# A change to a kernel

A Trainium2 kernel in Tile. Each change is traced through the code before it is run; then its result is given, and at the end why.

## The inputs

From the reference program:

~~~python
D_MODEL = 1024
BATCH = 1
SEQ = 1024
DEPTH = 2
NORM_EPS = 1e-5
N_EVEN = (DEPTH + 1) // 2
N_ODD = DEPTH // 2
POOL_WINDOWS = (2, 4, 8, 16)
N_POOL_GROUPS = len(POOL_WINDOWS)
POOL_WIDTH = D_MODEL
POOL_GC = POOL_WIDTH // N_POOL_GROUPS
CONV_WIDTH = D_MODEL
CONV_K = 3
EVEN_WIDTH = POOL_WIDTH + CONV_WIDTH
EVEN_IN = POOL_WIDTH + 3 * CONV_WIDTH + EVEN_WIDTH
HEAD_DIM = 64
N_HEADS = D_MODEL // HEAD_DIM
N_KV_HEADS = 2
GROUP = N_HEADS // N_KV_HEADS
ATTN_WIDTH = N_HEADS * HEAD_DIM
KV_WIDTH = N_KV_HEADS * HEAD_DIM
ODD_IN = ATTN_WIDTH + 2 * KV_WIDTH + ATTN_WIDTH
WINDOW = 128
Q_BLOCK = 128
ROPE_THETA = 500000.0
ROT_DIMS = HEAD_DIM // 4
kernel_name = "hybrid_pool_shortconv_swa_sink_trunk"
_first_inputs = setup_inputs
~~~

The reference program's inputs, by name, type and shape:

~~~text
x: float32 [1, 1024, 1024]
positions: int32 [1, 1024]
norm_g: float32 [2, 1024]
w_in_even: float32 [1, 1024, 6144]
w_pool: float32 [1, 4, 256, 256]
pool_scale: float32 [1, 1024]
conv_w: float32 [1, 3, 1024]
w_out_even: float32 [1, 2048, 1024]
w_in_odd: float32 [1, 1024, 2304]
b_in_odd: float32 [1, 2304]
attn_sinks: float32 [1, 16]
w_out_odd: float32 [1, 1024, 1024]
b_out_odd: float32 [1, 1024]
final_norm_g: float32 [1024]
~~~

## The kernel

This version passes the check below. Parts that the changes do not touch are left out, as marked.

~~~python
import contextlib
from fractions import Fraction
import concourse.bass as bass
import concourse.tile as tile
from concourse import mybir
from concourse.masks import make_identity
from concourse._compat import with_exitstack
F32 = mybir.dt.float32
F32R = mybir.dt.float32r
BF16 = mybir.dt.bfloat16
I32 = mybir.dt.int32
AF = mybir.ActivationFunctionType
ALU = mybir.AluOpType
AX = mybir.AxisListType
PSUM = bass.MemoryType.PSUM
P = 128
D = 1024
S = 1024
KT = D // P
NB = S // P
HALF = 512
WINDOWS = (2, 4, 8, 16)
HD = 64
NH = 16
EPS = 1e-5
NEG = -3.0e38
INV_FREQ = (1.0, 0.1939227432012558, 0.03760603070259094, 0.007292664609849453,
            0.0014142135623842478, 0.00027424818836152554, 5.3182957344688475e-05,
            1.0313385246263351e-05)
WARM = 8
W_BUFS = 9
QT_BUFS = 6
T3_BUFS = 14
LEAD = 3
AHEAD = 6
AHEAD1 = 9
WO_FIRST = [(0, 0), (1, 0), (0, 1), (1, 1)]
WO_PLAN = {(1, 0, 0): [(0, 2)], (1, 0, 2): [(1, 2)], (1, 0, 4): [(0, 3)], (1, 0, 6): [(1, 3)]}
STEPS = (1, 3, 4, 6)
PI_DIGITS = "3.14159265358979323846264338327950288419716939937510582097494459230781640628620899"
C_G1, C_G2, C_PS, C_W0, C_W1, C_W2, C_BZ, C_BO, C_BQ = (8 * i for i in range(9))
NCOL = 72
def _turn_pieces(n, bits):
    rest = 1 / (2 * Fraction(PI_DIGITS))
    step = Fraction(1, 2) ** (bits + 2)
    out = []
    for _ in range(n):
        q = round(rest / step)
        out.append(float(q * step))
        rest -= q * step
        step /= 2 ** bits
    return out
def _sin_cos_coeffs():
    pi = Fraction(PI_DIGITS)
    s, c, fact = [], [], Fraction(1)
    for n in range(0, 16):
        if n:
            fact *= n
        t = pi ** n / fact * (-1) ** (n // 2)
        (s if n % 2 else c).append(float(t))
    return s[:7], c[:8]
@with_exitstack
def trunk(ctx, tc, x, xT, g1, pos, cols, w_in, w_pool, w_out, w_l1, b_kv, sinks, w_o, g_fin, out):
    nc = tc.nc
    mm, tr = nc.tensor.matmul, nc.tensor.transpose
    act = nc.scalar.activation
    tt, stt, ts = nc.vector.tensor_tensor, nc.vector.scalar_tensor_tensor, nc.vector.tensor_scalar
    ptt = nc.gpsimd.tensor_tensor
    const = ctx.enter_context(tc.tile_pool(name="const", bufs=1))
    h1_dram = tc.dram_tile([2, D // 32, HALF, 32], F32, name="h1_dram")
    c_dram = tc.dram_tile([AHEAD, 2, P, HALF], F32, name="c_dram")
    o_dram = tc.dram_tile([16, 2, P, HALF], F32, name="o_dram")
    c1_dram = tc.dram_tile([AHEAD1, 2, P, HALF], F32, name="c1_dram")
    q_dram = tc.dram_tile([2, HD, NH, S], F32, name="q_dram")
    z_dram = tc.dram_tile([KT, P, S], F32, name="z_dram")
    pools = {}
    turn = [0]
    def psA(name=None):
        if "l1" in pools:
            return psB()
        turn[0] += 1
        return pools["ps"].tile([P, HALF], F32, name=name or ("psA", "psD")[turn[0] % 2], bufs=2)
    def psB(dtype=F32):
        return pools["ps"].tile([P, HALF], dtype, name="psB", bufs=4)
    colt = const.tile([P, NCOL], F32, name="colt")
    ident = const.tile([P, P], F32, name="ident")
    make_identity(nc, ident)
    identr = const.tile([P, P], F32R, name="identr")
    nc.vector.tensor_copy(out=identr, in_=ident)
    ones = const.tile([P, P], F32, name="ones")
    nc.gpsimd.memset(ones, 1.0)
    onesr = const.tile([P, P], F32R, name="onesr")
    nc.vector.tensor_copy(out=onesr, in_=ones)
    warm = const.tile([P, 1], F32, name="warm")
    act(out=warm, in_=ones[:, 0:1], func=AF.Silu)
    umask = const.tile([P, 1, P], I32, name="umask")
    nc.gpsimd.memset(umask, 1)
    nc.gpsimd.affine_select(out=umask[:, 0, :], in_=umask[:, 0, :], pattern=[[1, P]],
                            compare_op=ALU.is_gt, fill=0.0, base=0, channel_multiplier=-1)
    cinv = const.tile([P, 16], F32, name="cinv")
    for i in range(16):
        nc.gpsimd.memset(cinv[:, i:i + 1], 1.0 / (i + 1))
    rcol0 = const.tile([P, NB], F32, name="rcol0")
    rcol1 = const.tile([P, NB], F32, name="rcol1")
    def col(base, i):
        return colt[:, base + i:base + i + 1]
    def rsqrt_mean(pool, out_ap, sums, n, part=None):
        v = pool.tile([P, 8], F32, name="rs_v", bufs=2)[:, :n]
        y = pool.tile([P, 8], F32, name="rs_y", bufs=2)[:, :n]
        a = pool.tile([P, 8], F32, name="rs_a", bufs=2)[:, :n]
        if n == 1:
            h = pool.tile([P, 1], F32, name="rs_h", bufs=2)
            for dst, c in ((v, 1.0), (h, -0.5)):
                ts(out=dst, in0=sums, scalar1=part, scalar2=c / D, op0=ALU.add, op1=ALU.mult)
        else:
            ts(out=v, in0=sums, scalar1=1.0 / D, scalar2=EPS, op0=ALU.mult, op1=ALU.add)
        ts(out=y.bitcast(I32), in0=v.bitcast(I32), scalar1=-0.5, scalar2=float(0x5F3759DF),
           op0=ALU.mult, op1=ALU.add)
        for it in range(3):
            if n == 1:
                stt(out=a, in0=y, scalar=h, in1=y, op0=ALU.mult, op1=ALU.mult)
            else:
                tt(out=a, in0=y, in1=y, op=ALU.mult)
                stt(out=a, in0=a, scalar=-0.5, in1=v, op0=ALU.mult, op1=ALU.mult)
            stt(out=out_ap if it == 2 else y, in0=a, scalar=1.5, in1=y, op0=ALU.add, op1=ALU.mult)
    def diag_r(rcol, s):
        r = rcol[:, 4 * s:4 * s + 4]
        rh = const.tile([P, 4], F32R, name="rh", bufs=2)
        rl = const.tile([P, 4], F32, name="rl", bufs=2)
        nc.vector.tensor_copy(out=rh, in_=r)
        tt(out=rl, in0=r, in1=rh.bitcast(F32), op=ALU.subtract)
        dg = wp.tile([P, 2, 4, P], F32R, name="W")
        for i, v in enumerate((rh.bitcast(F32), rl)):
            tt(out=dg[:, i], in0=ident.unsqueeze(1).to_broadcast([P, 4, P]),
               in1=v.unsqueeze(2).to_broadcast([P, 4, P]), op=ALU.mult)
        return dg
    def spread_r(dg, bank):
        for i in range(2):
            mm(bank, lhsT=onesr, rhs=dg[:, i], start=(i == 0), stop=(i == 1))
        return bank
    def col_sums(acc):
        bank = psB()
        for b in range(4):
            mm(bank[:, 2 * b:2 * b + 2], lhsT=acc[:, b * P:(b + 1) * P], rhs=ones[:, 0:2],
               start=True, stop=True)
        return bank[:, 0:8].rearrange("p (b x) -> p b x", x=2)[:, :, 0]
    def split(dst_h, dst_l, src, sub=tt):
        nc.scalar.copy(out=dst_h, in_=src)
        sub(out=dst_l, in0=src, in1=dst_h.bitcast(F32), op=ALU.subtract)
    def mm3(dst, parts):
        n = len(parts)
        for i, (ah, al, bh, bl) in enumerate(parts):
            mm(dst, lhsT=ah, rhs=bh, start=(i == 0), stop=False)
            mm(dst, lhsT=ah, rhs=bl, start=False, stop=False)
            mm(dst, lhsT=al, rhs=bh, start=False, stop=(i == n - 1))
    def hs(s):
        return slice(s * HALF, (s + 1) * HALF)
    cos = const.tile([P, NB, 1, 8], F32, name="cos")
    sin = const.tile([P, NB, 1, 8], F32, name="sin")
    def rope_tables(pr):
        def rt(name, dtype=F32):
            return pr.tile([P, NB, 8], dtype, name=name)
        posi = pr.tile([P, NB], I32, name="posi")
        nc.sync.dma_start(out=posi, in_=pos)
        posf = pr.tile([P, NB, 1], F32, name="posf")
        nc.vector.tensor_copy(out=posf[:, :, 0], in_=posi)
        ang = rt("ang")
        for i, f in enumerate(INV_FREQ):
            ts(out=ang[:, :, i], in0=posf[:, :, 0], scalar1=f, scalar2=None, op0=ALU.mult)
        ah, al = rt("ah", F32R), rt("al")
        nc.vector.tensor_copy(out=ah, in_=ang)
        tt(out=al, in0=ang, in1=ah.bitcast(F32), op=ALU.subtract)
        MAGIC = 1.5 * 2.0 ** 23
        tq, tr_, tf = rt("tq"), rt("tr_"), rt("tf")
        def frac(dst, src):
            ts(out=tr_, in0=src, scalar1=MAGIC, scalar2=None, op0=ALU.add)
            ts(out=tr_, in0=tr_, scalar1=-MAGIC, scalar2=None, op0=ALU.add)
            tt(out=dst, in0=src, in1=tr_, op=ALU.subtract)
        first = True
        pieces = _turn_pieces(5, 12)
        for i, c in enumerate(pieces):
            for a in ((ah.bitcast(F32), al) if i < 4 else (ah.bitcast(F32),)):
                ts(out=tq, in0=a, scalar1=c, scalar2=None, op0=ALU.mult)
                for _ in range(2 if i < 2 else 1):
                    frac(tq, tq)
                if first:
                    nc.vector.tensor_copy(out=tf, in_=tq)
                    first = False
                else:
                    tt(out=tf, in0=tf, in1=tq, op=ALU.add)
        frac(tf, tf)
        f2, sn, cn = rt("f2"), rt("sn"), rt("cn")
        tt(out=f2, in0=tf, in1=tf, op=ALU.mult)
        cs_, cc_ = _sin_cos_coeffs()
        for dst, co in ((sn, cs_), (cn, cc_)):
# ... lines 196 to 198 left out
        stt(out=sn, in0=sn, scalar=cs_[0], in1=tf, op0=ALU.add, op1=ALU.mult)
        ts(out=cn, in0=cn, scalar1=1.0, scalar2=None, op0=ALU.add)
        stt(out=sin[:, :, 0, :], in0=sn, scalar=2.0, in1=cn, op0=ALU.mult, op1=ALU.mult)
        tt(out=sn, in0=sn, in1=sn, op=ALU.mult)
        ts(out=cos[:, :, 0, :], in0=sn, scalar1=-2.0, scalar2=1.0, op0=ALU.mult, op1=ALU.add)
    sink = const.tile([P, NH], F32, name="sink")
    nsink = const.tile([P, NH], F32, name="nsink")
    bkv = const.tile([P, 256], F32, name="bkv")
    def small_loads():
        nc.sync.dma_start(out=bkv, in_=b_kv.to_broadcast([P, 256]))
        nc.sync.dma_start(out=sink, in_=sinks.to_broadcast([P, NH]))
        ts(out=nsink, in0=sink, scalar1=-1.0, scalar2=None, op0=ALU.mult)
    wp = ctx.enter_context(tc.tile_pool(name="wp", bufs=W_BUFS, side="right"))
    p0 = tc.alloc_tile_pool(name="l0", bufs=4, side="right")
    def W(shape, dtype=F32):
        return wp.tile(shape, dtype, name="W")
    def T():
        return p0.tile([P, 16 + S], F32, name="T", bufs=4)
    def t3(dtype=F32):
        return pools["t3"].tile([P, HALF], dtype, name="t3", bufs=pools.get("t3n", T3_BUFS))
    KP = [P, KT, P]
    units = [w_out[m, kh] for s in range(2) for m in range(8) for kh in range(2)]
    raws, done = [], []
    def load_to(n):
        while len(raws) < min(n, len(units)):
            raws.append(W(KP))
            nc.sync.dma_start(out=raws[-1], in_=units[len(raws) - 1])
    def split_to(n):
        load_to(n)
        while len(done) < min(n, len(units)):
            h, lo = W(KP, F32R), W(KP, F32R)
            split(h, lo, raws[len(done)])
            done.append([(h[:, k, :], lo[:, k, :]) for k in range(KT)])
    taken = [0]
    def take(ahead=1):
        i = taken[0]
        taken[0] += 1
        split_to(i + 1 + ahead)
        load_to(i + 3 + ahead)
        return done[i]
    ordered = contextlib.ExitStack()
    def order():
        ordered.enter_context(tc.manual_schedule(
            engines={mybir.EngineType.Activation, mybir.EngineType.DVE, mybir.EngineType.SP}))
    order_ = ("A11", "S2", "S1", "S3", "A12", "A22", "S4")
    class Strassen:
# ... lines 245 to 260 left out
        def load_w(self, i, j):
            self.wraw[i, j] = W(KP)
            nc.sync.dma_start(out=self.wraw[i, j], in_=self.src[self.pairs[i][j]])
        def load_for(self, n):
            if n < len(self.prods):
                i, what = self.prods[n]
                if what == "A11":
                    self.load_w(i, 0)
                if i < self.first and what == "S2":
                    self.load_w(i, 0)
                    self.load_w(i, 1)
# ... lines 272 to 305 left out
        def product(self, dst, i, what, b, start=True):
            self.prepare_to(self.at[i, what] + 1 + self.lead)
            w, x = self.whl[i, what], self.ops[b]
            for k in range(4):
                for n, (hw, hx) in enumerate(((0, 0), (0, 1), (1, 0))):
                    mm(dst, lhsT=w[:, hw, k], rhs=x[hx][:, k], start=start and k + n == 0,
                       stop=k == 3 and n == 2, skip_group_check=not start)
        def go_ahead(self, *steps):
            for st in steps:
                i, what = self.prods[len(self.ahead)]
# ... lines 316 to 326 left out
                for f in st:
                    f()
        def pair(self, i, outs, c11, steps=((),) * 5, after=lambda: None):
            bank, product = self.bank, self.product
            def run(n):
                for f in steps[n]:
                    f()
            if i < self.first:
                p1, c = self.ahead[i, 0], self.ahead[i, 1]
                if i or not self.keep0:
                    p1, c = t3(), t3()
                    for j, t in enumerate((p1, c)):
                        nc.sync.dma_start(out=t, in_=self.ahead[i, j])
                c11(c)
            else:
                p1 = t3()
                b1 = bank()
                product(b1, i, "A11", "B11")
                nc.scalar.copy(out=p1, in_=b1)
            o12, o21, o22 = outs
            u2_ = self.u2(i)
            b2 = bank()
            product(b2, i, "S2", "T2")
            tt(out=u2_, in0=b2, in1=p1, op=ALU.add)
            self.finish_pair()
            run(0)
            b3 = bank()
            product(b3, i, "S1", "T1")
            run(1)
            b2 = bank()
            product(b2, i, "S3", "T3")
            tt(out=p1, in0=b2, in1=u2_, op=ALU.add)
            tt(out=o22, in0=b3, in1=p1, op=ALU.add)
            run(2)
            if i >= self.first:
                product(b1, i, "A12", "B21", False)
                c11(b1)
            b4 = bank()
            product(b4, i, "A22", "T4")
            tt(out=o21, in0=b4, in1=p1, op=ALU.add)
            run(3)
            def rest():
                product(b3, i, "S4", "B22", False)
                tt(out=o12, in0=b3, in1=u2_, op=ALU.add)
                run(4)
                after()
            if self.defer:
                self.rest = rest
            else:
                rest()
        def finish_pair(self):
            if self.rest:
                self.rest, f = None, self.rest
                f()
    def cast(o, src, ks):
        return [lambda k=k: nc.scalar.copy(out=o[0][:, k], in_=src[:, k]) for k in ks]
    def low(o, src, ks):
        return [lambda k=k: tt(out=o[1][:, k], in0=src[:, k], in1=o[0][:, k].bitcast(F32),
                               op=ALU.subtract) for k in ks]
    def combine(out, a, b, op, ks):
        return [lambda k=k: tt(out=out[:, k], in0=a[:, k], in1=b[:, k], op=op) for k in ks]
    HK = (slice(0, 2), slice(2, 4))
    def run(steps):
        for f in steps:
            f()
    ps0 = tc.alloc_tile_pool(name="ps0", bufs=8, space=PSUM)
    bp = tc.alloc_tile_pool(name="bp", bufs=1)
    def bank():
        return ps0.tile([P, HALF], F32, name="b")
    U, Z, CH, BZ = ({} for _ in range(4))
    pairs = []
    def add(d, i, m0, m1):
        d[i] = len(pairs)
        pairs.append((m0, m1))
# ... lines 401 to 409 left out
    st0 = Strassen(w_in, pairs, AHEAD, c_dram, bank,
                   lambda i: pools["t3"].tile([P, 4, P], F32, name="S1", bufs=2) if i else
                   T()[:, 0:HALF].rearrange("p (k c) -> p k c", c=P),
                   lambda i: t3() if i else T()[:, 0:HALF], True)
    ops, pair, go_ahead = st0.ops, st0.pair, st0.go_ahead
    for n in ("T1", "B22", "B21", "T3", "T2", "B11"):
        ops[n] = tuple([bp.tile([P, 4, HALF], F32R, name=f"{n}{'hl'[i]}") for i in range(2)])
    yp = tc.alloc_tile_pool(name="yp", bufs=1)
    xp = tc.alloc_tile_pool(name="xp", bufs=1, side="right")
    Y = {n: yp.tile([P, 4, HALF], F32, name=f"y{n}") for n in ("11", "21", "12", "22")}
    wu = const.tile([P, 128], F32, name="wu")
    nc.vector.memset(wu, 0.0)
    wu = wu.bitcast(BF16)
    def warm_up(n):
        wb = bank()
        for _ in range(n):
            mm(wb[:, 0:256], lhsT=wu[:, 0:P], rhs=wu, start=True, stop=True)
    order()
    ss = const.tile([P, NB], F32, name="ss0")
    xb = {}
    gB = W([P, D])
    def load_x(b):
        xb[b] = T()[:, 0:D] if b < 4 else xp.tile([P, D], F32, name=f"x{b}")
        nc.sync.dma_start(out=xb[b], in_=x[b * P:(b + 1) * P, :])
    def square(b):
        act(out=W([P, D], BF16), in_=xb[b], func=AF.Square, accum_out=ss[:, b:b + 1])
    def normed(b):
        stt(out=xb[b], in0=xb[b], scalar=rcol0[:, b:b + 1], in1=gB, op0=ALU.mult, op1=ALU.mult)
    def turned(b):
        s, bb = divmod(b, 4)
        for kh in range(2):
            bk = bank()
            for i in range(4):
                k = 4 * kh + i
                tr(bk[:, i * P:(i + 1) * P], xb[b][:, k * P:(k + 1) * P], ident)
            (nc.vector.tensor_copy if kh and b < 4 else nc.scalar.copy)(
                out=Y[f"{kh + 1}{s + 1}"][:, :, bb * P:(bb + 1) * P],
                in_=bk.rearrange("p (k c) -> p k c", c=P))
# ... lines 448 to 481 left out
    tp = tc.alloc_tile_pool(name="tp", bufs=1, side="right", reuse_waits="tile")
    ops["T4"] = tuple([tp.tile([P, 4, HALF], F32R, name=f"T4{'hl'[i]}") for i in range(2)])
# ... lines 484 to 494 left out
    pools["t3"] = tc.alloc_tile_pool(name="bt", bufs=1, reuse_waits="tile")
    st0.lead = LEAD
    spilled, last = [], []
    def spill(f, s, t):
        spilled.append(nc.sync.dma_start(out=o_dram[f, s], in_=t))
# ... lines 500 to 502 left out
        dst = sa
# ... lines 504 to 511 left out
        tt(out=src[:, 16:16 + w - 1], in0=src[:, 16:16 + w - 1], in1=cinv[:, 0:w - 1],
           op=ALU.mult)
        tt(out=src[:, 16:16 + w - 1], in0=src[:, 16:16 + w - 1], in1=ua[:, 16:16 + w - 1],
           op=ALU.subtract)
        stt(out=src[:, 16 + w - 1:], in0=src[:, 16 + w - 1:], scalar=1.0 / w,
            in1=ua[:, 16 + w - 1:], op0=ALU.mult, op1=ALU.subtract)
        return src
    def parts(src):
        res = []
        for s in range(2):
            h, lo = t3(F32R), t3(F32R)
            split(h, lo, half(src, s))
            res.append((h, lo))
        return res
    def half(t, s):
        return t[:, 16 + s * HALF:16 + (s + 1) * HALF]
    def silu_(dst, src):
        act(out=dst, in_=src, func=AF.Silu)
    def z_pair(i):
        o = [[t3(), t3()], [t3(), t3()]]
        pair(i, (o[0][1], o[1][0], o[1][1]), lambda b1: silu_(o[0][0], b1))
        for d in range(2):
            for s in range(2):
                if d or s:
                    silu_(o[d][s], o[d][s])
        return o
    def load_mix(g):
        raw = W([P, 2, 256])
        nc.sync.dma_start(out=raw, in_=w_pool[g])
        hl = W([P, 2, 2, 256], F32R)
        split(hl[:, 0], hl[:, 1], raw)
        return hl
    def mix(g, o, pl):
        w = load_mix(g)
        for s in range(2):
            for d in range(2):
                f = 2 * g + d
                dst = bank()
                mm3(dst, [(w[:, 0, c, d * P:(d + 1) * P], w[:, 1, c, d * P:(d + 1) * P],
                           pl[c][s][0], pl[c][s][1]) for c in range(2)])
                stt(out=o[d][s], in0=dst, scalar=col(C_PS, f), in1=o[d][s],
                    op0=ALU.mult, op1=ALU.mult)
                spill(f, s, o[d][s])
    def u_pair(g):
        ua = [T(), T()]
        for t in ua:
            nc.gpsimd.memset(t[:, 0:16], 0.0)
        pair(U[g], (half(ua[0], 1), half(ua[1], 0), half(ua[1], 1)),
             lambda c: nc.scalar.copy(out=half(ua[0], 0), in_=c))
        return [windows(t, WINDOWS[g]) for t in ua]
# ... lines 562 to 566 left out
        tt(out=half(cu, 0), in0=c0, in1=h0, op=ALU.mult)
        tt(out=half(cu, 1), in0=c1, in1=h1_, op=ALU.mult)
        v = T()
        act(out=v[:, 0:S], in_=cu[:, 16:16 + S], func=AF.Copy, scale=col(C_W2, j))
        stt(out=v[:, 0:S], in0=cu[:, 15:15 + S], scalar=col(C_W1, j), in1=v[:, 0:S],
            op0=ALU.mult, op1=ALU.add)
        stt(out=v[:, 0:S], in0=cu[:, 14:14 + S], scalar=col(C_W0, j), in1=v[:, 0:S],
            op0=ALU.mult, op1=ALU.add)
# ... lines 575 to 580 left out
        tt(out=b1_, in0=b1_, in1=v[:, hs(1)], op=ALU.mult)
# ... lines 582 to 589 left out
    def gated(g, src):
        pl = [parts(t) for t in src]
        mix(g, z_pair(Z[g]), pl)
    for g in range(4):
# ... lines 594 to 599 left out
        if g == 0:
            gated(g, src)
            with tc.tile_pool(name="rope", bufs=1) as pr, tc.issue_after(spilled[-1].ins):
# ... lines 603 to 609 left out
    big = ctx.enter_context(tc.tile_pool(name="big", bufs=16, reuse_waits="tile"))
    ps = tc.alloc_tile_pool(name="ps", bufs=4, space=PSUM, reuse_waits="tile")
    pools["ps"] = ps
    def U2(dtype=F32R):
        return big.tile([P, 2, HALF], dtype, name="U")
    late = []
    r0 = tc.alloc_tile_pool(name="r0", bufs=16, reuse_waits="tile")
    def operands(s, raw):
        res = []
        for f in range(0, 16, 2):
            h, lo = U2(), U2()
            for i in range(2):
                t = raw(f + i)
                split(h[:, i, :], lo[:, i, :], t)
                res.append((h[:, i, :], lo[:, i, :]))
            if s == 0 and f == 4:
                split_to(2)
        return res
# ... lines 628 to 630 left out
    for f in range(15):
        raw0[f] = r0.tile([P, HALF], F32, name="r")
# ... lines 633 to 639 left out
    yp = tc.alloc_tile_pool(name="y1", bufs=1, reuse_waits="tile")
    Y = {n: yp.tile([P, 4, HALF], F32, name=f"y{n}") for n in ("11", "21", "12", "22")}
    misc = tc.alloc_tile_pool(name="misc", bufs=1, side="right", reuse_waits="tile")
    bq_ = tc.alloc_tile_pool(name="b1", bufs=1, reuse_waits="tile")
    ops1 = {n: tuple([bq_.tile([P, 4, HALF], F32R, name=f"{n}{'hl'[i]}") for i in range(2)])
            for n in ("B11", "B21")}
    def t2():
        return misc.tile([P, HALF], F32, name="t2", bufs=4)
    def T2():
        return misc.tile([P, HALF], F32, name="T", bufs=4)
    def raw1(f):
        t = misc.tile([P, HALF], F32, name="raw", bufs=6)
        nc.sync.dma_start(out=t, in_=o_dram[f, 1])
        return t
    def put_aside(s, m, h1):
        hT = T2()
        nc.vector.transpose(out=hT, in_=h1.rearrange("p (r j) -> p j r", j=16))
        nc.sync.dma_start(
            out=h1_dram[s, 4 * m:4 * m + 4].rearrange("i (r j) c -> (i r) (j c)", j=16), in_=hT)
    rrow = [None, None]
    def stats1(s, acc):
        rsqrt_mean(const, rcol1[:, 4 * s:4 * s + 4], col_sums(acc), 4)
        rrow[s] = diag_r(rcol1, s)
    def spread1(s):
        dg, rrow[s] = rrow[s], misc.tile([P, HALF], F32, name="rrow", bufs=1)
        nc.scalar.copy(out=rrow[s], in_=spread_r(dg, psB()))
    def normed1(s, y):
        rb = rrow[s].unsqueeze(1).to_broadcast([P, 2, HALF])
        return [lambda k=k: tt(out=y[:, k], in0=y[:, k], in1=rb, op=ALU.mult) for k in HK]
    acc = None
    for s in range(2):
        for m in range(8):
# ... lines 672 to 676 left out
            for kh in range(2):
                w = take()
                for k in range(KT):
                    f = 8 * kh + k
                    mm(dst, lhsT=w[k][0], rhs=oHL[f][0], start=(f == 0), stop=False)
                    mm(dst, lhsT=w[k][0], rhs=oHL[f][1], start=False, stop=False)
                    mm(dst, lhsT=w[k][1], rhs=oHL[f][0], start=False, stop=(f == 15))
            if s == 1:
                y, o = (Y["11"], ops1["B11"]) if m < 4 else (Y["21"], ops1["B21"])
                if m == 0:
                    stats1(0, acc)
# ... lines 688 to 691 left out
                elif m in (3, 6):
                    run(cast(o, y, HK) + low(o, y, HK))
            if s == 0 and m == 7:
                oHL = operands(1, raw1)
            h1 = t2()
# ... lines 697 to 700 left out
            if m == 0:
                acc = misc.tile([P, HALF], F32, name="acc", bufs=2)
                act(out=acc, in_=h1, func=AF.Square)
            else:
                act(out=xin, in_=h1, func=AF.Square)
                tt(out=acc, in0=acc, in1=xin, op=ALU.add)
            put_aside(s, m, hb)
    st1 = Strassen(w_l1, [(8, 9)] + [(2 * i, 2 * i + 1) for i in (0, 1, 2, 3, 5, 6, 7, 8)],
                   AHEAD1, c1_dram, lambda: pools["ps"].tile([P, HALF], F32, name="b"),
                   lambda i: keep.tile([P, 4, P], F32, name="S1", bufs=1), lambda i: t3(), False)
    st1.ops.update(ops1)
    st1.load_for(0)
    st1.load_for(1)
    st1.prepare_to(2)
    ps.release()
    pools["ps"] = ps = tc.alloc_tile_pool(name="ps1", bufs=4, space=PSUM, reuse_waits="tile")
    pools["l1"] = True
    y11, y12, y21, y22 = Y["11"], Y["12"], Y["21"], Y["22"]
    class Tiles:
        def __init__(self):
            self.t = [U2(), U2()]
        def __getitem__(self, ix):
            k = ix[1]
            return self.t[k.start // 2] if isinstance(k, slice) else self.t[k // 2][:, k % 2]
    o1 = st1.ops
    st1.store = nc.scalar.dma_start
    st1.go_ahead([], [lambda: stats1(1, acc)], [lambda: spread1(1)],
                 [lambda: run(normed1(1, y22) + normed1(1, y12))])
    misc.release()
    keep = ctx.enter_context(tc.tile_pool(name="keep", bufs=1, side="right", reuse_waits="tile"))
    kT = keep.tile([P, 4, S], F32R, name="kT")
    vtok = keep.tile([P, NB, P], F32, name="vtok")
    neg = keep.tile([P, 1], F32, name="neg")
    nc.gpsimd.memset(neg, NEG)
    tp = tc.alloc_tile_pool(name="tp1", bufs=1, side="right", reuse_waits="tile")
    for n in ("T2", "T1", "T3", "T4"):
        o1[n] = (Tiles(), Tiles())
    o1["B22"] = tuple([tp.tile([P, 4, HALF], F32R, name=f"B22{'hl'[i]}") for i in range(2)])
    st1.go_ahead(combine(y12, y22, y12, ALU.subtract, HK),
                 cast(o1["T3"], y12, HK) + combine(y11, y12, y11, ALU.add, HK),
                 cast(o1["T2"], y11, HK) + low(o1["T3"], y12, HK),
                 low(o1["T2"], y11, HK),
                 combine(y12, y22, y11, ALU.subtract, HK) + cast(o1["B22"], y22, HK),
                 cast(o1["T1"], y12, HK) + combine(y21, y21, y11, ALU.subtract, HK),
                 cast(o1["T4"], y21, HK) + low(o1["T1"], y12, HK),
                 low(o1["T4"], y21, HK), low(o1["B22"], y22, HK), [], [], [], [], [])
    bq_.release()
    yp.release()
    pools["t3"] = ctx.enter_context(tc.tile_pool(name="t3b", bufs=1, reuse_waits="tile"))
    pools["t3n"] = 14
    st1.lead = LEAD
    p1_ = tc.alloc_tile_pool(name="l1", bufs=2, reuse_waits="tile")
    kvt = {}
    st1.defer = True
    st1.pair(0, [kvt.setdefault(n, t3()) for n in ((0, 1), (1, 0), (1, 1))],
             lambda c: kvt.setdefault((0, 0), c))
    def rotary(x, n, b):
        x1, x2 = x[:, :, 0:8], x[:, :, 8:16]
        c = cos[:, b, :, :].to_broadcast([P, n, 8])
        s_ = sin[:, b, :, :].to_broadcast([P, n, 8])
        t = [p1_.tile([P, n, 8], F32, name=f"rot{i}", bufs=2) for i in range(4)]
        ptt(out=t[0], in0=x1, in1=c, op=ALU.mult)
        ptt(out=t[1], in0=x2, in1=s_, op=ALU.mult)
        ptt(out=t[2], in0=x2, in1=c, op=ALU.mult)
        ptt(out=t[3], in0=x1, in1=s_, op=ALU.mult)
        ptt(out=x1, in0=t[0], in1=t[1], op=ALU.subtract)
        ptt(out=x2, in0=t[2], in1=t[3], op=ALU.add)
    khl = {}
    def kv(b):
        s, bb = divmod(b, 4)
        bank = psB()
        for j in range(2):
            tr(bank[:, j * P:(j + 1) * P], kvt[j, s][:, bb * P:(bb + 1) * P], ident)
        kk = p1_.tile([P, 2, 1, HD], F32, name="kk")
        tt(out=kk.rearrange("p a b d -> p (a b d)"), in0=bank[:, 0:P], in1=bkv[:, 0:P], op=ALU.add)
        tt(out=vtok[:, b, :], in0=bank[:, P:256], in1=bkv[:, P:256], op=ALU.add)
        rotary(kk[:, :, 0, :], 2, b)
        kh = p1_.tile([P, 2, 2, HD], F32R, name="kh", bufs=3)
        kl = p1_.tile([P, 2, 2, HD], F32R, name="kl", bufs=3)
        kd = kk.to_broadcast([P, 2, 2, HD])
        nc.scalar.copy(out=kh, in_=kd)
        tt(out=kl, in0=kd, in1=kh.bitcast(F32), op=ALU.subtract)
        khl[b] = (kh, kl)
    def transpose_k(b):
        kh, kl = khl.pop(b)
        bank = psB(F32R)
        for g in range(2):
            tr(bank[:, 2 * g * P:(2 * g + 1) * P], kh[:, g], identr)
            tr(bank[:, (2 * g + 1) * P:(2 * g + 2) * P], kl[:, g], identr)
        nc.scalar.copy(out=kT[:, :, b * P:(b + 1) * P],
                       in_=bank.rearrange("p (a c) -> p a c", c=P).bitcast(F32))
    tabs = []
    for i, src in enumerate((cos, sin)):
        ex = p1_.tile([P, NB, 8, NH], F32, name="ex")
        nc.gpsimd.tensor_copy(out=ex, in_=src.rearrange("p b o i -> p (b o) i").unsqueeze(3)
                              .to_broadcast([P, NB, 8, NH]))
        tab = p1_.tile([P, S], F32, name=f"tab{i}", bufs=1)
        for s in range(2):
            bk = psB()
            for bb in range(4):
                tr(bk[:, bb * P:(bb + 1) * P], ex[:, 4 * s + bb].rearrange("p i h -> p (i h)"),
                   ident)
            nc.scalar.copy(out=tab[:, hs(s)], in_=bk)
        tabs.append(tab)
    kv_steps = [lambda: kv(0), lambda: kv(1)]
    for b in range(NB):
        if b + 2 < NB:
            kv_steps.append(lambda b=b: kv(b + 2))
        kv_steps.append(lambda b=b: transpose_k(b))
    def between(n=5):
        return [[kv_steps.pop(0)] if kv_steps else [] for _ in range(n)]
    def q_store(t, s, x, biased):
        hi, lo = t3(F32R), t3()
        if biased:
            nc.scalar.copy(out=hi, in_=x)
            tt(out=lo, in0=x, in1=hi.bitcast(F32), op=ALU.subtract)
        else:
            act(out=hi, in_=x, func=AF.Identity, bias=col(C_BQ, t))
            stt(out=lo, in0=x, scalar=col(C_BQ, t), in1=hi.bitcast(F32), op0=ALU.add,
                op1=ALU.subtract)
        for j, o in enumerate((hi.bitcast(F32), lo)):
            (nc.sync if j else nc.scalar).dma_start(out=q_dram[j, 8 * t:8 * t + 8, :, hs(s)].rearrange(
                "i h c -> (i h) c"), in_=o)
    def turn_pair(s, x1, x2):
        c, sn = tabs[0][:, hs(s)], tabs[1][:, hs(s)]
        a, b, d = t3(), t3(), t3()
        stt(out=a, in0=x1, scalar=col(C_BQ, 0), in1=c, op0=ALU.add, op1=ALU.mult)
        stt(out=b, in0=x2, scalar=col(C_BQ, 1), in1=sn, op0=ALU.add, op1=ALU.mult)
        stt(out=d, in0=x2, scalar=col(C_BQ, 1), in1=c, op0=ALU.add, op1=ALU.mult)
        stt(out=x1, in0=x1, scalar=col(C_BQ, 0), in1=sn, op0=ALU.add, op1=ALU.mult)
        tt(out=a, in0=a, in1=b, op=ALU.subtract)
        tt(out=d, in0=d, in1=x1, op=ALU.add)
        q_store(0, s, a, True)
        q_store(1, s, d, True)
    def q_pair(i):
        o = {n: t3() for n in ((0, 1), (1, 0), (1, 1))}
        def done(s):
            if i:
                for j in range(2):
                    q_store(2 * i + j, s, o[j, s], False)
            else:
                kv_steps.insert(2 + 4 * s, lambda: turn_pair(s, o[0, s], o[1, s]))
        steps = between()
        steps[3].append(lambda: done(0))
        st1.pair(1 + i, [o[0, 1], o[1, 0], o[1, 1]], lambda c: o.setdefault((0, 0), c), steps,
                 lambda: done(1))
    for i in range(4):
# ... lines 848 to 851 left out
    pe = ctx.enter_context(tc.tile_pool(name="pe", bufs=2, reuse_waits="tile"))
    woH, woL = [None] * 16, [None] * 16
    wo_raw = {}
    def fetch_wo(n, k2):
        wo_raw[n, k2] = W([P, 2, HALF])
        nc.sync.dma_start(out=wo_raw[n, k2], in_=w_o[n, k2])
    def load_wo(n, k2):
        if (n, k2) not in wo_raw:
            fetch_wo(n, k2)
        raw = wo_raw[n, k2]
        h, lo = U2(), U2()
        split(h, lo, raw)
        for i in range(2):
            woH[8 * n + 2 * k2 + i], woL[8 * n + 2 * k2 + i] = h[:, i], lo[:, i]
    def t4(dtype=F32):
        return t3(dtype).rearrange("p (h c) -> p h c", c=P)
    qTs = {}
    def load_q(b, js):
        if (b, js) not in qTs and b < NB:
            qTs[b, js] = [pe.tile([P, HALF], F32R, name="qT", bufs=QT_BUFS) for _ in range(2)]
            for g, t in enumerate(qTs[b, js]):
                h = 8 * g + 4 * js
                nc.gpsimd.dma_start(out=t.rearrange("p (h c) -> p h c", c=P), in_=q_dram[
                    :, :, h:h + 4, b * P:(b + 1) * P].rearrange("a d h c -> (a d) h c"))
    def queries(b, js):
        load_q(b, js)
        load_q(*((b, 1) if js == 0 else (b + 1, 0)))
        return qTs.pop((b, js))
    pts = {}
    def scores(b, js, qT):
        cols_ = slice(8 * js, 8 * js + 8)
        smax = pe.tile([P, 8], F32, name="smax")
        den = pe.tile([P, 8], F32, name="den")
        res = [pe.tile([P, 4, P], F32, name=f"pt{js}", bufs=2) for _ in range(2)]
        um = umask.to_broadcast([P, 2, P])
        def pair(g, i2):
            bank = psB()
            bv = bank.rearrange("p (h c) -> p h c", c=256)
            at = 4 * g + 2 * i2
            for i in range(2):
                lq = qT[g][:, (2 * i2 + i) * P:(2 * i2 + i + 1) * P]
                lo, dst = (0, bv[:, i, P:256]) if b == 0 else ((b - 1) * P, bv[:, i, :])
                mm(dst, lhsT=lq, rhs=kT[:, 2 * g, lo:(b + 1) * P], start=True, stop=False)
                mm(dst, lhsT=lq, rhs=kT[:, 2 * g + 1, lo:(b + 1) * P], start=False, stop=True)
            if b == 0:
                nc.vector.copy_predicated(out=bv[:, :, P:256], mask=um,
                                          data=neg.unsqueeze(1).to_broadcast([P, 2, P]))
            else:
                nc.vector.copy_predicated(out=bv[:, :, P:256], mask=um, data=bv[:, :, 0:P])
            m = smax[:, at:at + 2]
            nc.vector.tensor_reduce(out=m, in_=bv[:, :, P:256], axis=AX.X, op=ALU.max)
            stt(out=m, in0=m, scalar=-0.125, in1=nsink[:, 8 * js + at:8 * js + at + 2],
                op0=ALU.mult, op1=ALU.min)
            for i in range(2):
                act(
                    out=res[g][:, 2 * i2 + i, :], in_=bv[:, i, P:256], func=AF.Exp, scale=0.125,
                    bias=smax[:, at + i:at + i + 1], accum_out=den[:, at + i:at + i + 1])
        def norm():
            es = pe.tile([P, 8], F32, name="es")
            tt(out=es, in0=sink[:, cols_], in1=smax, op=ALU.add)
            act(out=es, in_=es, func=AF.Exp)
            tt(out=es, in0=den, in1=es, op=ALU.add)
            nc.vector.reciprocal(out=es, in_=es)
            for g in range(2):
                ptt(out=res[g], in0=res[g],
                    in1=es[:, 4 * g:4 * g + 4].unsqueeze(2).to_broadcast([P, 4, P]), op=ALU.mult)
        def last():
            pair(1, 1)
            norm()
        return res, [lambda: pair(0, 0), lambda: pair(0, 1), lambda: pair(1, 0), last]
    z_out = []
    def gates():
        for at_, s_, c in z_out:
            act(out=c, in_=c, func=AF.Silu, bias=col(C_BZ, at_))
        for at_, s_, c in z_out:
            nc.scalar.dma_start(out=z_dram[at_, :, hs(s_)], in_=c)
        z_out.clear()
    def z_pair(i, steps):
        o = {n: t3() for n in ((0, 1), (1, 0), (1, 1))}
        def most():
            z_out.extend((2 * i + j, s_, o[j, s_]) for j, s_ in ((0, 0), (1, 1), (1, 0)))
            gates()
        steps[3].append(most)
        st1.pair(5 + i, [o[0, 1], o[1, 0], o[1, 1]], lambda c: o.setdefault((0, 0), c), steps,
                 lambda: z_out.append((2 * i, 1, o[0, 1])))
    vp = {}
    def values(b):
        t = pe.tile([P, 4, HD], F32R, name="vp", bufs=3)
        v = vtok[:, b, :].rearrange("p (g d) -> p g d", d=HD)
        split(t[:, 0::3, :], t[:, 1:3, :], v)
        vp[b] = t
    def probs(b, js):
        terms = []
        for g in range(2):
            bank = psB()
            for i in range(4):
                tr(bank[:, i * P:(i + 1) * P], pts[b, js][g][:, i, :], ident)
            curH, curL = t4(F32R), t4(F32R)
            split(curH, curL, bank.rearrange("p (h c) -> p h c", c=P))
            if b:
                prvH, prvL = t4(F32R), t4(F32R)
                for a, t in ((prvH, curH), (prvL, curL)):
                    nc.gpsimd.affine_select(out=a, in_=t.bitcast(F32), pattern=[[0, 4], [-1, P]],
                                            compare_op=ALU.is_gt, fill=0.0, base=0,
                                            channel_multiplier=1)
                    nc.gpsimd.affine_select(out=t, in_=t.bitcast(F32), pattern=[[0, 4], [1, P]],
                                            compare_op=ALU.is_ge, fill=0.0, base=0,
                                            channel_multiplier=-1)
                terms.append((vp[b - 1], g, prvH, prvL))
            terms.append((vp[b], g, curH, curL))
        return terms
    def attend(b, js, terms):
        dst = []
        for g in range(2):
            bank = psA("psA")
            ops = [(v[:, 2 * g:2 * g + 2, :].rearrange("p a d -> p (a d)"), p)
                   for v, gg, h, lo in terms if gg == g for p in (h, lo)]
            for i, (v, p) in enumerate(ops):
                mm(bank, lhsT=v, rhs=p, start=(i == 0), stop=(i == len(ops) - 1))
            dst.append(bank.rearrange("p (j c) -> p j c", c=P))
        low, at, zt = t4(), t4(), t4()
        nc.sync.dma_start(out=zt, in_=z_dram[4 * js:4 * js + 4, :, b * P:(b + 1) * P].rearrange(
            "m p c -> p m c"))
        for g in range(2):
            own, other = slice(g * HD, (g + 1) * HD), slice((1 - g) * HD, (2 - g) * HD)
            nc.scalar.copy(out=low[own], in_=dst[g][other])
            tt(out=at[own], in0=dst[g][own], in1=low[own], op=ALU.add)
        tt(out=at, in0=at, in1=zt, op=ALU.mult)
        aH = pe.tile([P, 4, P], F32R, name="aH", bufs=3)
        aL = pe.tile([P, 4, P], F32R, name="aL", bufs=3)
        split(aH, aL, at)
        return aH, aL
    def weights_at(*at):
        for n, k2 in WO_PLAN.get(at, ()):
            load_wo(n, k2)
    def project(b, js, a, dst, parts, between, summed):
        for i in range(len(parts) * 4):
            n, c = parts[i // 4]
            kk = i % 4
            k = 4 * js + kk
            if i in STEPS and between:
                between.pop(0)()
            weights_at(b, js, i)
            o = dst[i // 4]
            mm(o, lhsT=a[0][:, kk, :], rhs=woH[8 * n + k][:, c], start=(k == 0), stop=False)
            mm(o, lhsT=a[0][:, kk, :], rhs=woL[8 * n + k][:, c], start=False, stop=False)
            mm(o, lhsT=a[1][:, kk, :], rhs=woH[8 * n + k][:, c], start=False, stop=(k == KT - 1))
            if js and kk == 3:
                summed(i // 4, slice(n * HALF + c.start, n * HALF + c.stop))
    def finish(b, h2, ss):
        r = pe.tile([P, 1], F32, name="rfin")
        if b == NB - 1:
            rsqrt_mean(const, r, ss[:, 2:3], 1, ss[:, 0:1])
            ts(out=h2[:, hs(1)], in0=h2[:, hs(1)], scalar1=r, scalar2=None, op0=ALU.mult)
            act(out=h2[:, hs(0)], in_=h2[:, hs(0)], func=AF.Copy, scale=r)
            for n in (1, 0):
                nc.sync.dma_start(out=out[b * P:(b + 1) * P, hs(n)], in_=h2[:, hs(n)])
            return
        rsqrt_mean(const, r, ss[:, 1:2], 1, ss[:, 0:1])
        act(out=h2, in_=h2, func=AF.Copy, scale=r)
        nc.scalar.dma_start(out=out[b * P:(b + 1) * P, :], in_=h2)
    halves = [(0, slice(0, HALF)), (1, slice(0, HALF))]
    thirds = [(0, slice(0, HALF)), (1, slice(0, 256)), (1, slice(256, HALF))]
    prev, terms = [], {}
    z_pair(0, [[] for _ in range(5)])
    steps = [[]]
    for js in range(2):
        pts[0, js], fs = scores(0, js, queries(0, js))
        steps += [[f] for f in fs]
    values(0)
    z_pair(1, [steps[0], steps[1] + steps[5], steps[2] + steps[6], steps[3] + steps[7],
               steps[4] + steps[8]])
    for js in range(2):
        qT = queries(1, js)
        terms = {}
        pts[1, js], fs = scores(1, js, qT)
        steps = [[f] for f in fs] + [[lambda js=js, t=terms: prev.append(attend(0, js, t[0]))]]
        steps[0 if js else 2].append(lambda js=js, t=terms: t.setdefault(0, probs(0, js)))
        if js:
            for i, a_ in enumerate(WO_FIRST):
                steps[min(2 + i // 2, 4)].append(lambda a_=a_: fetch_wo(*a_))
        z_pair(2 + js, steps)
    st1.finish_pair()
    gates()
    tp.release()
    ps.release()
    pools["ps"] = ctx.enter_context(tc.tile_pool(name="ps2", bufs=4, space=PSUM,
                                                 reuse_waits="tile"))
    del pools["l1"]
    end = ctx.enter_context(tc.tile_pool(name="end", bufs=1, side="right", reuse_waits="tile"))
    gfin = end.tile([P, D], F32, name="gfin")
    nc.sync.dma_start(out=gfin, in_=g_fin.to_broadcast([P, D]))
    for n, k2 in WO_FIRST:
        load_wo(n, k2)
    for b in range(1, NB + 1):
        last = b == NB
        if not last:
            values(b)
        a, dst = [], []
        def summed(i, c):
            junk = dst[i]
            tt(out=h2[:, c], in0=dst[i], in1=h2[:, c], op=ALU.add)
            act(out=junk, in_=h2[:, c], func=AF.Square, accum_out=ss[:, i:i + 1])
            if i == 0:
                ts(out=ss[:, 0:1], in0=ss[:, 0:1], scalar1=D * EPS, scalar2=None, op0=ALU.add)
            ptt(out=h2[:, c], in0=h2[:, c], in1=gfin[:, c], op=ALU.mult)
            if last and i == 1:
                tt(out=ss[:, 0:1], in0=ss[:, 0:1], in1=ss[:, 1:2], op=ALU.add)
        for js in range(2):
            steps = []
            if js == 0:
                h2 = W([P, D])
                sb, bb = divmod(b - 1, 4)
                nc.sync.dma_start(
                    out=h2.rearrange("p (f c) -> p f c", c=32),
                    in_=h1_dram[sb, :, bb * P:(bb + 1) * P, :].rearrange("f p c -> p f c"))
                ss = pe.tile([P, 3], F32, name="ss")
            if b + 1 < NB:
                qT = queries(b + 1, js)
            if not last:
                terms = probs(b, js)
            if b + 1 < NB:
                pts[b + 1, js], steps = scores(b + 1, js, qT)
            if js == 0:
                dst = [psA("psD") for _ in range(2)]
                if last:
                    dst = [dst[0], dst[1][:, 0:256], psB()[:, 0:256]]
            project(b, js, prev[js], dst, thirds if last else halves, steps, summed)
            for f in steps:
                f()
            if not last:
                a.append(attend(b, js, terms))
        finish(b - 1, h2, ss)
        prev = a
def tile_trunk(tc, *args):
    with tc.manual_schedule(engines={mybir.EngineType.PE}):
        trunk(tc, *args)
def kernel(**inputs):
# ... lines 1090 to 1094 left out
    def stationary(w):
        k, n = w.shape
        return f(w.reshape(k // P, P, n // P, P).transpose(2, 1, 0, 3))
    def cols(v):
        return v.reshape(-1, P).T
    wo_e = a["w_out_even"][0]
    w_odd, b_odd = a["w_in_odd"][0], a["b_in_odd"][0]
    pair = np.arange(D).reshape(2, 8, HD).transpose(1, 0, 2).reshape(-1)
    byd = np.arange(D).reshape(NH, HD).T.reshape(-1)
    arrays = {
# ... lines 1105 to 1124 left out
    args = [nc.dram_tensor(k, v.shape, mybir.dt.from_np(v.dtype), kind="ExternalInput").ap()
            for k, v in arrays.items()]
    o = nc.dram_tensor("out", (S, D), F32, kind="ExternalOutput").ap()
# ... lines 1128 to 1132 left out
~~~

## The check

Each version is built for the chip and then run in the instruction-level simulator with its race detector on. The run must end, and the outputs must be finite and agree with the reference within bounds. A version can fail by a data race, a semaphore race, a deadlock, NaN or inf, wrong values, a read of memory that it has not written, or a refusal by the build. The simulator fills memory that was never written with NaN and refuses most reads of bytes that still belong to an earlier tile. Tile gives a tile its slot at its first write; tiles of one tag take their slots in the order in which the code first writes them, while other ready work may be reordered; a deadlock over slots is found when the kernel is built. The race detector takes semaphore waits and drains, with what follows from them, as order. Queue order serves between TensorE's matmuls and transposes, except in the row-tile case below; on another engine it does not order a compute instruction's write after an earlier compute instruction's read, whatever the distance. It also counts as data races, when nothing orders them, two engines on one PSUM bank and 32-partition quadrant, reads included; two matmuls from different row tiles of one tiling mode into one bank and quadrant; and two Pool instructions in which different Q7 cores both read or both write the same 16 partitions, the cores being counted from each operand's start partition. A wait on an engine's compute instruction covers its earlier compute instructions. Most reads of SBUF or PSUM bytes last written under another tensor's name are refused, padding included.

## Change 1, to the kernel above

~~~diff
--- before.py
+++ after.py
@@ -29,7 +29,6 @@
             1.0313385246263351e-05)
 WARM = 8
 W_BUFS = 9
-QT_BUFS = 6
 T3_BUFS = 14
 LEAD = 3
 AHEAD = 6
@@ -117,12 +116,14 @@
         ts(out=y.bitcast(I32), in0=v.bitcast(I32), scalar1=-0.5, scalar2=float(0x5F3759DF),
            op0=ALU.mult, op1=ALU.add)
         for it in range(3):
+            z = out_ap if it == 2 else y
             if n == 1:
-                stt(out=a, in0=y, scalar=h, in1=y, op0=ALU.mult, op1=ALU.mult)
+                ts(out=a, in0=y, scalar1=y, scalar2=h, op0=ALU.mult, op1=ALU.mult)
+                ts(out=z, in0=a, scalar1=1.5, scalar2=y, op0=ALU.add, op1=ALU.mult)
             else:
                 tt(out=a, in0=y, in1=y, op=ALU.mult)
                 stt(out=a, in0=a, scalar=-0.5, in1=v, op0=ALU.mult, op1=ALU.mult)
-            stt(out=out_ap if it == 2 else y, in0=a, scalar=1.5, in1=y, op0=ALU.add, op1=ALU.mult)
+                stt(out=z, in0=a, scalar=1.5, in1=y, op0=ALU.add, op1=ALU.mult)
     def diag_r(rcol, s):
         r = rcol[:, 4 * s:4 * s + 4]
         rh = const.tile([P, 4], F32R, name="rh", bufs=2)
@@ -747,7 +748,7 @@
     bq_.release()
     yp.release()
     pools["t3"] = ctx.enter_context(tc.tile_pool(name="t3b", bufs=1, reuse_waits="tile"))
-    pools["t3n"] = 14
+    pools["t3n"] = 12
     st1.lead = LEAD
     p1_ = tc.alloc_tile_pool(name="l1", bufs=2, reuse_waits="tile")
     kvt = {}
@@ -865,18 +866,23 @@
             woH[8 * n + 2 * k2 + i], woL[8 * n + 2 * k2 + i] = h[:, i], lo[:, i]
     def t4(dtype=F32):
         return t3(dtype).rearrange("p (h c) -> p h c", c=P)
-    qTs = {}
+    qraw = {}
     def load_q(b, js):
-        if (b, js) not in qTs and b < NB:
-            qTs[b, js] = [pe.tile([P, HALF], F32R, name="qT", bufs=QT_BUFS) for _ in range(2)]
-            for g, t in enumerate(qTs[b, js]):
+        if (b, js) not in qraw and b < NB:
+            qraw[b, js] = [t4(), t4()]
+            for g, raw in enumerate(qraw[b, js]):
                 h = 8 * g + 4 * js
-                nc.gpsimd.dma_start(out=t.rearrange("p (h c) -> p h c", c=P), in_=q_dram[
-                    :, :, h:h + 4, b * P:(b + 1) * P].rearrange("a d h c -> (a d) h c"))
+                nc.sync.dma_start(out=raw, in_=q_dram[:, :, h:h + 4, b * P:(b + 1) * P].rearrange(
+                    "a d h c -> (a d) h c"))
     def queries(b, js):
         load_q(b, js)
+        res = []
+        for raw in qraw.pop((b, js)):
+            t = pe.tile([P, HALF], F32R, name="qT", bufs=4)
+            nc.scalar.copy(out=t, in_=raw.rearrange("p h c -> p (h c)"))
+            res.append(t)
         load_q(*((b, 1) if js == 0 else (b + 1, 0)))
-        return qTs.pop((b, js))
+        return res
     pts = {}
     def scores(b, js, qT):
         cols_ = slice(8 * js, 8 * js + 8)
@@ -900,9 +906,10 @@
                 nc.vector.copy_predicated(out=bv[:, :, P:256], mask=um, data=bv[:, :, 0:P])
             m = smax[:, at:at + 2]
             nc.vector.tensor_reduce(out=m, in_=bv[:, :, P:256], axis=AX.X, op=ALU.max)
-            stt(out=m, in0=m, scalar=-0.125, in1=nsink[:, 8 * js + at:8 * js + at + 2],
-                op0=ALU.mult, op1=ALU.min)
             for i in range(2):
+                h = 8 * js + at + i
+                ts(out=m[:, i:i + 1], in0=m[:, i:i + 1], scalar1=-0.125, scalar2=nsink[:, h:h + 1],
+                   op0=ALU.mult, op1=ALU.min)
                 act(
                     out=res[g][:, 2 * i2 + i, :], in_=bv[:, i, P:256], func=AF.Exp, scale=0.125,
                     bias=smax[:, at + i:at + i + 1], accum_out=den[:, at + i:at + i + 1])
@@ -935,48 +942,54 @@
         st1.pair(5 + i, [o[0, 1], o[1, 0], o[1, 1]], lambda c: o.setdefault((0, 0), c), steps,
                  lambda: z_out.append((2 * i, 1, o[0, 1])))
     vp = {}
+    vals = [[[pe.tile([P, 3, HD], F32R, name=f"v{n}{i}{j}", bufs=1) for n in "hl"]
+             for j in range(3 - i)] for i in range(2)]
+    for pair_ in vals[0] + vals[1]:
+        for t in pair_:
+            ts(out=t[:, 1], in0=ident[:, 0:HD], scalar1=0.0, scalar2=None, op0=ALU.mult)
     def values(b):
-        t = pe.tile([P, 4, HD], F32R, name="vp", bufs=3)
-        v = vtok[:, b, :].rearrange("p (g d) -> p g d", d=HD)
-        split(t[:, 0::3, :], t[:, 1:3, :], v)
-        vp[b] = t
+        for i in range(2 if b else 1):
+            v = vtok[:, b, :]
+            if i:
+                v = pe.tile([P, P], F32, name="vd", bufs=1)
+                ptt(out=v, in0=vtok[:, b, :], in1=vtok[:, b - 1, :], op=ALU.subtract)
+            vp[b, i] = vals[i][b % (3 - i)]
+            h, lo = (t[:, 0::2, :] for t in vp[b, i])
+            split(h, lo, v.rearrange("p (g d) -> p g d", d=HD))
+    zts = {}
+    def load_z(b, js):
+        if b < NB:
+            zts[b, js] = zt = pe.tile([P, 4, P], F32, name="zt", bufs=2)
+            nc.sync.dma_start(out=zt, in_=z_dram[4 * js:4 * js + 4, :, b * P:(b + 1) * P]
+                              .rearrange("m p c -> p m c"))
     def probs(b, js):
         terms = []
         for g in range(2):
             bank = psB()
             for i in range(4):
                 tr(bank[:, i * P:(i + 1) * P], pts[b, js][g][:, i, :], ident)
-            curH, curL = t4(F32R), t4(F32R)
-            split(curH, curL, bank.rearrange("p (h c) -> p h c", c=P))
+            h, lo = t4(F32R), t4(F32R)
+            split(h, lo, bank.rearrange("p (h c) -> p h c", c=P))
+            terms.append((vp[max(b - 1, 0), 0], g, h, lo))
             if b:
-                prvH, prvL = t4(F32R), t4(F32R)
-                for a, t in ((prvH, curH), (prvL, curL)):
-                    nc.gpsimd.affine_select(out=a, in_=t.bitcast(F32), pattern=[[0, 4], [-1, P]],
-                                            compare_op=ALU.is_gt, fill=0.0, base=0,
-                                            channel_multiplier=1)
-                    nc.gpsimd.affine_select(out=t, in_=t.bitcast(F32), pattern=[[0, 4], [1, P]],
+                own = t4(F32R), t4(F32R)
+                for a, t in zip(own, (h, lo)):
+                    nc.gpsimd.affine_select(out=a, in_=t.bitcast(F32), pattern=[[0, 4], [1, P]],
                                             compare_op=ALU.is_ge, fill=0.0, base=0,
                                             channel_multiplier=-1)
-                terms.append((vp[b - 1], g, prvH, prvL))
-            terms.append((vp[b], g, curH, curL))
+                terms.append((vp[b, 1], g, *own))
         return terms
     def attend(b, js, terms):
-        dst = []
+        bank = psA("psA")
         for g in range(2):
-            bank = psA("psA")
-            ops = [(v[:, 2 * g:2 * g + 2, :].rearrange("p a d -> p (a d)"), p)
-                   for v, gg, h, lo in terms if gg == g for p in (h, lo)]
+            ops = [(v[n][:, g:g + 2].rearrange("p a d -> p (a d)"), p)
+                   for v, gg, h, lo in terms if gg == g
+                   for n, p in ((0, h), (1, h), (0, lo))]
             for i, (v, p) in enumerate(ops):
-                mm(bank, lhsT=v, rhs=p, start=(i == 0), stop=(i == len(ops) - 1))
-            dst.append(bank.rearrange("p (j c) -> p j c", c=P))
-        low, at, zt = t4(), t4(), t4()
-        nc.sync.dma_start(out=zt, in_=z_dram[4 * js:4 * js + 4, :, b * P:(b + 1) * P].rearrange(
-            "m p c -> p m c"))
-        for g in range(2):
-            own, other = slice(g * HD, (g + 1) * HD), slice((1 - g) * HD, (2 - g) * HD)
-            nc.scalar.copy(out=low[own], in_=dst[g][other])
-            tt(out=at[own], in0=dst[g][own], in1=low[own], op=ALU.add)
-        tt(out=at, in0=at, in1=zt, op=ALU.mult)
+                mm(bank, lhsT=v, rhs=p, start=(g == i == 0), stop=(g == 1 and i == len(ops) - 1))
+        at = t4()
+        tt(out=at, in0=bank.rearrange("p (j c) -> p j c", c=P), in1=zts.pop((b, js)), op=ALU.mult)
+        load_z(*((b, 1) if js == 0 else (b + 1, 0)))
         aH = pe.tile([P, 4, P], F32R, name="aH", bufs=3)
         aL = pe.tile([P, 4, P], F32R, name="aL", bufs=3)
         split(aH, aL, at)
@@ -1027,6 +1040,8 @@
         pts[1, js], fs = scores(1, js, qT)
         steps = [[f] for f in fs] + [[lambda js=js, t=terms: prev.append(attend(0, js, t[0]))]]
         steps[0 if js else 2].append(lambda js=js, t=terms: t.setdefault(0, probs(0, js)))
+        if js == 0:
+            load_z(0, 0)
         if js:
             for i, a_ in enumerate(WO_FIRST):
                 steps[min(2 + i // 2, 4)].append(lambda a_=a_: fetch_wo(*a_))
~~~

### Trace

1. The hunks, in order.
 - `QT_BUFS` is removed.
 - `rsqrt_mean`, n == 1: two `stt` become `ts` with pointer scalars `y` and `h`.
 - `pools["t3n"]` goes from 14 to 12, so tag "t3" of pool t3b loses two 2 KiB slots.
 - `load_q`/`queries`: q is loaded by SP into two t3 tiles, and ACT then copies it to "qT" (4 slots instead of 6).
 - `scores`: one `stt` on two columns becomes two `ts` on one column each.
 - `values`: ten persistent [P,3,64] tiles, zero in the middle, plus "vd".
 - `load_z`/`zts`: z is prefetched from `z_dram` into "zt", 2 slots.
 - `probs`: the whole matrix pairs with the previous block's values, the causal part with the difference.
 - `attend`: one PSUM bank takes both g; `low` and the cross-partition copy go; z comes from `zts`, then the next `load_z` is issued.
 - The js loop of pairs 2 and 3 calls `load_z(0, 0)` when js == 0.

2. rsqrt. Before: a = (y·h)·y, then (a+1.5)·y. Now a = (y·y)·h, then `scalar1=1.5, scalar2=y` gives (a+1.5)·y. `y` is [P,8][:, :1] and `h` is [P,1], both fp32, so they share a dtype. On it == 2, `z` is `out_ap`, as before. Closed.

3. scores. `m[:, i:i+1]` becomes min(−0.125·m, nsink[h]) with h = 8·js+at+i, the same column as before. The `act` reads `smax[:, at+i]` after the `ts` that writes it. Both columns are done before `norm` reads smax. Closed.

4. Is the mask algebra right? `umask` is 1 where key c > query p, so those entries hold the previous block. After `tr`, the partition is the key and the free index is the query. `own` keeps query − key ≥ 0. The sum is full·v(b−1) + own·(v(b)−v(b−1)), which equals the previous part times v(b−1) plus own·v(b). At b = 0 the masked entries are exp of about −3e38·0.125, so 0, and `vp[max(b - 1, 0), 0]` is vp[0,0]. Correct.

5. Values tiles. `t[:, 0::2, :]` fills rows 0 and 2, and the `ts` times 0.0 on finite `ident` fills row 1 before any read. For g = 0, `[:, 0:2]` is (v0, 0); for g = 1, `[:, 1:3]` is (0, v1). Output partitions 0–63 hold g = 0 and 64–127 hold g = 1, as `at` did before. The single group starts at `g == i == 0` and stops at the last matmul of g = 1, in one psA bank. For b = 1, terms use vals[0][0] and vals[1][1]; for b = 7, vals[0][0] and vals[1][1], with values(7) having written vals[0][1]. No live tile is overwritten ahead of its reader in code order. Dropping lo·lo leaves a tiny term. `vd` is a Pool subtract of two SBUF operands over the same partitions, legal. Closed.

6. Slots of t3, now 12. `go_ahead` gets 4 + 14 = 18 steps, two per pair for nine pairs, which agrees with AHEAD1 = 9, so each pair also loads `p1, c = t3(), t3()`.
 - z pair 2 when o21 is written: raw(1,1) 2, the previous o01 1, c, p1, u2, terms(0,0) 4, o22, o21: 12.
 - z pair 3 at `attend(0,0)`: terms 4, o01 1, c, p1, u2, raw(2,0) 2, `at`: 11. At its o21: o01, c, p1, u2, terms(0,1) 4, raw 2, o22, o21: 12.
 - Main loop: 8 terms, 2 raw, 1 `at`: 11.
 These fit.

7. The q phase with 12. `done(0)` of q_pair(0) inserts turn_pair(0) at index 2, so it runs as step 2 of q_pair(1). Held there: kvt of s = 1 2, q_pair(0)'s outputs 4, and c, p1, u2, o22 of the new pair 4, so 10. `a, b` make 12 and `d` would be the 13th, while `b` is freed only by `tt(out=a, in0=a, in1=b...)`, coded after `d`. If DVE is held to code order here, the build finds a slot deadlock. If it is free, that subtract goes first and `b` frees a slot; later x1 and x2 free two more for `hi, lo`. The `order()` stack is an ExitStack whose closing lies in left-out lines, so this stays possible, not shown.

8. Space. t3 −4 KiB, qT −4 KiB, zt +4 KiB, vals 10·768 B against 3·1 KiB, vd +0.5 KiB: about +1 KiB. The total cannot be formed.

9. z prefetch: who writes what `load_z` reads? `z_pair(i, ...)` stores `z_dram` rows 2i and 2i+1 through `gates`. Called from `most` in step 3, `gates` stores (2i,0), (2i+1,1), (2i+1,0); (2i,1) follows at the next `gates`.
 - `load_z(0, 0)` reads rows 0–3, columns 0–127. It comes after z_pair(1), whose `most` stored (2,0) and (3,0). Rows 0 and 1 came earlier. Written.
 - `attend(0, 0, ...)` is the fifth step of z_pair(2). With `st1.defer = True`, it runs in `rest`, called by `self.finish_pair()` inside z_pair(3), just before `run(0)`.
 - There `load_z(*((b, 1) if js == 0 ...))` is `load_z(0, 1)`, which reads `z_dram[4:8, :, 0:128]`.
 - Rows 4 and 5 at s = 0 were stored by z_pair(2)'s `most`. Rows 6 and 7 come from z_pair(3), whose `most` is in step 3, after this point.

10. Can something save that read? Dependencies follow code order: the later `nc.scalar.dma_start(out=z_dram[at_, ...])` for rows 6 and 7 is a write after this read, so it is made to wait for the read. Without the deferral the read would be earlier still. No printed line writes rows 6 or 7 before. The old code issued its z load inside attend(0,1) itself, the fifth step of z_pair(3), run by the last `st1.finish_pair()` after `most`. The removed load carried that ordering. So half of zt(0,1), [P, 2:4, :], comes from DRAM never written, on every schedule.

11. Other prefetches: `attend(0,1)` issues load_z(1,0) after z_pair(3)'s `most`, and rows 0–3 are complete. Later blocks run after the final `gates()`; `load_z(8, 0)` is skipped by `b < NB`. Block 0, js = 1 is the only bad one.

12. Weighing. The certain fault is the read of `z_dram[6:8, :, 0:128]` before its first write. It would otherwise carry NaN through `tt(out=at...)` into output rows 0–127. The slot shortage of step 7 would be met sooner, at build, but depends on an unseen line. The forecast is a read of never-written memory, with NaN on the way as the neighbouring reading and the slot deadlock behind it.

Verdict before the run: it reads memory that it has not written, or goes out of bounds (chance of passing: 4 in 100).

### Result

The version produced NaN or inf.

~~~text
NonfiniteError: z_dram_67 has 32768 nan elements, 50%
~~~

## Trying a fix

Steps 9 and 10 found it. `load_z(0, 1)` reads 4·128·128 = 65536 elements of `z_dram`; rows 6 and 7 account for the 32768 NaN ones, 50%. Issuing this one load after z_pair(3)'s `most` supplies the missing order and keeps the prefetch.

~~~diff
--- before.py
+++ after.py
@@ -990,5 +990,6 @@
         at = t4()
         tt(out=at, in0=bank.rearrange("p (j c) -> p j c", c=P), in1=zts.pop((b, js)), op=ALU.mult)
-        load_z(*((b, 1) if js == 0 else (b + 1, 0)))
+        if b or js:
+            load_z(*((b, 1) if js == 0 else (b + 1, 0)))
         aH = pe.tile([P, 4, P], F32R, name="aH", bufs=3)
         aL = pe.tile([P, 4, P], F32R, name="aL", bufs=3)
@@ -1047,4 +1048,5 @@
                 steps[min(2 + i // 2, 4)].append(lambda a_=a_: fetch_wo(*a_))
         z_pair(2 + js, steps)
+    load_z(0, 1)
     st1.finish_pair()
     gates()
~~~

`most` runs in step 3 of z_pair(3), before that call returns, while `attend(0, 1)` waits for the last `st1.finish_pair()`. The new call lies between them, so rows 4 to 7 are stored and `zts` holds its entry. Tag "zt" still has at most two live tiles, and t3 gains none. The build already accepted the slots. What remains is a fault in the new value sums or later blocks that the NaN hid, which looks unlikely. Chance of passing: 88 in 100.

The patched version passed the check.

The check passed, so the moved read no longer meets unwritten rows and no hidden fault shows there; the patched version was not run on a chip. The patch cures the fault. When the load is issued, row 6 is stored only for tokens 0 to 511, since its other half waits for the last `gates()`; the load reads tokens 0 to 127, so that is enough. The head of `steps[4]` for js = 1, before `attend`, would also serve. The two hunks ran only together.

## Why change 1 failed

The deciding rule comes from the check and from the way dependencies are built: they follow code order, so a store coded after a load waits for it and cannot feed it, and in the simulator memory never written holds NaN. The original kernel was protected by loading z inside `attend` itself, which for block 0, js = 1 runs after `most` of `z_pair(3)`.

A chip would be harmed too, by the code's order: the gates of rows 6 and 7 for tokens 0 to 127 would be stale DRAM contents (not run).

The trace in hindsight. Steps 9 and 10 decided it, and both hold. The verdict chose the neighbouring kind: it named a read of unwritten memory, and the run reported the same fault as NaN, found in `z_dram`.

Step 7 rested on left-out lines, the closing of `ordered`. Its count stands at 10 held, 12 with `a, b`, and `d` as the 13th. The patched version keeps `pools["t3n"] = 12` and the same `turn_pair`, and it built, so no deadlock arises there. That pass also shows that the slots of step 6 suffice, and settles the space doubt of step 8 and the value algebra of steps 4 and 5 within the check's bounds.

To carry over. When a load from a DRAM scratch tile is moved earlier as a prefetch, list which call stores each row it reads and place both in the true call order, deferred steps included. A store coded after the load cannot supply its data.
